# A change to a kernel

A Trainium2 kernel in Tile for eight cores. Each change is traced through the code before it is run; then its result is given, and at the end why.

## The inputs

From the reference program:

~~~python
D_MODEL = 1024
BATCH = 1
SEQ = 512
DEPTH = 1
CTX_LEN = 256
GRID_W = 64
EPS = 1e-6
DN_HEADS = 8
DN_DK = 128
DN_DV = 128
DN_QK = DN_HEADS * DN_DK
DN_V = DN_HEADS * DN_DV
DN_CONV = 3
DN_CHUNK = 64
ATTN_HEADS = 8
ATTN_KV_HEADS = 2
ATTN_GROUP = ATTN_HEADS // ATTN_KV_HEADS
ATTN_DH = 128
ATTN_Q = ATTN_HEADS * ATTN_DH
ATTN_KV = ATTN_KV_HEADS * ATTN_DH
Q_BLOCK = 128
ROPE_THETA = 10000.0
ROPE_FREQS = ATTN_DH // 4
FFN_HIDDEN = 2816
FFN_RES_WEIGHT = 0.5
N_MOD = 9
IN_SIZES = (2 * DN_QK + DN_V, DN_V, 4 * DN_HEADS, ATTN_Q, 2 * ATTN_KV, 2 * D_MODEL)
IN_W = 2 * DN_QK + DN_V + DN_V + 4 * DN_HEADS + ATTN_Q + 2 * ATTN_KV + 2 * D_MODEL
kernel_name = 'hybrid_deltanet_gqa_macaron_prefix_block'
_drawn_inputs = setup_float32
def setup_float32(seed: int = 0) -> dict:
    key = jax.random.key(0)
    ks = jax.random.split(key, 28)
    f32 = jnp.float32
    def nrm(i, shape, std):
        return std * jax.random.normal(ks[i], shape, f32)
    def gain(i, shape):
        return 1.0 + 0.1 * jax.random.normal(ks[i], shape, f32)
    dt = jnp.exp(jax.random.uniform(ks[15], (DEPTH, 2, DN_HEADS), f32, math.log(1e-3), math.log(1e-1)))
    return {
        'x': nrm(0, (BATCH, SEQ, D_MODEL), 1.0),
        'c': nrm(1, (BATCH, D_MODEL), 1.0),
        'ctx': nrm(2, (BATCH, CTX_LEN, D_MODEL), 1.0),
        'c_ctx': nrm(3, (D_MODEL,), 1.0),
        'w_mod': nrm(4, (DEPTH, D_MODEL, N_MOD * D_MODEL), 0.5 * D_MODEL ** -0.5),
        'b_mod': nrm(5, (DEPTH, N_MOD * D_MODEL), 0.01),
        'ffn1_pre': gain(6, (DEPTH, D_MODEL)),
        'ffn1_post': gain(7, (DEPTH, D_MODEL)),
        'ffn1_w_gu': nrm(8, (DEPTH, D_MODEL, 2 * FFN_HIDDEN), D_MODEL ** -0.5),
        'ffn1_w_down': nrm(9, (DEPTH, FFN_HIDDEN, D_MODEL), FFN_HIDDEN ** -0.5),
        'mix_pre': gain(10, (DEPTH, D_MODEL)),
        'mix_post': gain(11, (DEPTH, D_MODEL)),
        'w_in': nrm(12, (DEPTH, D_MODEL, IN_W), D_MODEL ** -0.5),
        'dn_conv': nrm(13, (DEPTH, DN_CONV, 2 * DN_QK + DN_V), DN_CONV ** -0.5),
        'dn_a_log': jnp.log(jax.random.uniform(ks[14], (DEPTH, 2, DN_HEADS), f32, 1.0, 16.0)),
        'dn_dt_bias': dt + jnp.log(-jnp.expm1(-dt)),
        'dn_out_norm': gain(16, (DEPTH, DN_DV)),
        'w_dn_out': nrm(17, (DEPTH, DN_V, D_MODEL), DN_V ** -0.5),
        'attn_q_norm': gain(18, (DEPTH, ATTN_DH)),
        'attn_k_norm': gain(19, (DEPTH, ATTN_DH)),
        'w_attn_out': nrm(20, (DEPTH, ATTN_Q, D_MODEL), ATTN_Q ** -0.5),
        'w_out': nrm(21, (DEPTH, D_MODEL, D_MODEL), D_MODEL ** -0.5),
        'ffn2_pre': gain(22, (DEPTH, D_MODEL)),
        'ffn2_post': gain(23, (DEPTH, D_MODEL)),
        'ffn2_w_gu': nrm(24, (DEPTH, D_MODEL, 2 * FFN_HIDDEN), D_MODEL ** -0.5),
        'ffn2_w_down': nrm(25, (DEPTH, FFN_HIDDEN, D_MODEL), FFN_HIDDEN ** -0.5),
    }
def setup_float32(seed=0):
    import zlib
    import numpy as np
    out = dict(_drawn_inputs(seed))
    spreads = {}
    factors = {'b_mod': 3.823,
     'ffn1_post': 3.426,
     'attn_q_norm': 8.0,
     'attn_k_norm': 8.0,
     'ffn2_pre': 2.87,
     'ffn2_post': 3.91,
     'dn_out_norm': 3.493}
    for name, (base, spread) in spreads.items():
        noise = np.random.default_rng([zlib.crc32(name.encode()), seed]).standard_normal(out[name].shape)
        drawn = base * np.exp(spread * noise) if base else spread * noise
        out[name] = jnp.asarray(drawn.astype(out[name].dtype))
    for name, factor in factors.items():
        out[name] = (out[name] * factor).astype(out[name].dtype)
    return out
def setup_inputs():
    return {k: jnp.asarray(v).astype(jnp.bfloat16) for k, v in setup_float32(0).items()}
~~~

## The kernel

This version passes the check below. Parts that the changes do not touch are left out, as marked.

~~~python
import math
import numpy as np
import ml_dtypes
import concourse.bass as bass
from concourse import mybir
AF = mybir.ActivationFunctionType
ALU = mybir.AluOpType
AX = mybir.AxisListType
BF = mybir.dt.bfloat16
F32 = mybir.dt.float32
G8 = [list(range(8))]
EPS = 1e-6
# ... lines 13 to 15 left out
GR = [("c", 32, 256, 0, 1), ("x", 48, 384, 32, 0), ("y", 16, 128, 80, 0)]
def input_shard_spec():
    return {}
def _tables():
# ... lines 20 to 29 left out
    for lv in range(7):
        s = 1 << lv
# ... lines 32 to 40 left out
    c1 = np.concatenate([ident, sel], 1)
# ... lines 42 to 48 left out
    return c1.astype(ml_dtypes.bfloat16), c2.astype(ml_dtypes.bfloat16), cs
def kernel(tc, ins, outs):
    nc = tc.nc
    V, A, T, PL, SP = nc.vector, nc.scalar, nc.tensor, nc.gpsimd, nc.sync
    pid = nc.partition_id()
    out = outs[0]
    c1n, c2n, csn = _tables()
    c1d = nc.inline_tensor(c1n, name="cst1")
# ... lines 57 to 59 left out
    def dep(a, b):
        tc.add_manual_dep(a.ins, b.ins.name, SYNC, reason="order")
    from contextlib import ExitStack
    es = ExitStack()
    with es:
        sb = es.enter_context(tc.sbuf_pool(name="sb", bufs=1))
# ... lines 66 to 72 stand in the diff
        def wt(shape, dt, name, bufs=2):
            return wk.tile(shape, dt, name=name, tag=name, bufs=bufs)
        c1 = st([128, 144], BF, "c1")
        c2 = st([128, 5 * 128 + 14 * 128], BF, "c2")
        cs = st([128, 2, 512], F32, "cs")
        ident = c1[:, 0:128]
        sel = c1[:, 128:144]
# ... lines 80 to 82 left out
        LM = c2[:, 640:640 + 14 * 128].rearrange("p (l d i) -> p l d i", l=7, d=2)
        early = st([128, 2816], BF, "early")
        xo = early[0:96, 0:1024]
        er = st([26, 128], BF, "er")
        fr = st([59, 128], BF, "fr")
# ... lines 88 to 90 left out
        def kv(t, k, n, o=0):
            return t[:, o:o + k * n].rearrange("p (k n) -> p k n", k=k)
        wm = kv(W1, 8, 1152)
        wat = kv(W1, 8, 1024)
        wgu2, wd2 = kv(W1, 8, 704), kv(W1, 3, 1024, 5632)
        wgu1, wd1 = kv(W2, 8, 704), kv(W2, 3, 1024, 5632)
        wdn = kv(W2, 8, 1024)
        win = W3[:].rearrange("p (k a n) -> p k a n", k=8, a=9)
        wou = kv(W3, 8, 1024)
        wba32 = st([128, 8, 32], BF, "wba32")
# ... lines 101 to 116 stand in the diff
            if len(loads) >= 3:
                dep(d, loads[-3])
            loads.append(d)
            return d
        def ld_gu(w, src):
            s = src[0].rearrange("(k p) n -> p k n", p=128)
            for kk in range(0, 8, 4):
                ld(w[:, kk:kk + 4, 0:HS], s[:, kk:kk + 4, bass.ds(pid * HS, HS)])
                ld(w[:, kk:kk + 4, HS:2 * HS], s[:, kk:kk + 4, bass.ds(pid * HS + HID, HS)])
        def ld_d(w, src):
            s = src[0]
            ld(w[:, 0:2, :], s[bass.ds(pid * HS, 256), :].rearrange("(h p) n -> p h n", p=128))
            ld(w[0:96, 2, :], s[bass.ds(pid * HS + 256, 96), :])
        ld_gu(wgu1, ins["ffn1_w_gu"])
        ld_d(wd1, ins["ffn1_w_down"])
        for k0 in range(0, 8, 2):
            ld(wm[:, k0:k0 + 2, 256:1152], wmd[:, k0:k0 + 2, bass.ds(pid * 896 + 2048, 896)])
        r0 = 0
# ... lines 135 to 141 stand in the diff
        for nm in ("ffn1_post", "mix_pre", "mix_post", "ffn2_pre", "ffn2_post"):
            ldrow(nm, 8, ins[nm][0].rearrange("(k p) -> k p", p=128))
        for q in range(3):
            ldrow("cv%d" % q, 3, ins["dn_conv"][0, :, bass.ds(pid * 128 + q * 1024, 128)])
        for nm in ("dn_out_norm", "attn_q_norm", "attn_k_norm"):
            ldrow(nm, 1, ins[nm][0:1, :])
        ld(c2[:], c2d[:, :])
        wi = ins["w_in"][0].rearrange("(k p) n -> p k n", p=128)
        kvh = pid // 4
        cols = {"q": pid * 128, "k": pid * 128 + 1024, "v": pid * 128 + 2048, "z": pid * 128 + 3072,
                "qa": pid * 128 + 4128, "ka": kvh * 128 + 5152, "va": kvh * 128 + 5408}
        WI = {"k": 0, "v": 1, "ka": 2, "va": 3, "q": 4, "z": 5, "qa": 6, "g0": 7, "g1": 8}
        for nm in ("k", "v"):
# ... lines 155 to 162 stand in the diff
        ld(win[:, 4:8, 7:9, :].rearrange("p k a n -> p k (a n)"), wi[:, 4:8, bass.ds(pid * 256 + 5664, 256)])
        ld(cs[:].rearrange("p a t -> p (a t)"), csd[:, :])
        def ld_out(w, nm):
            s = ins[nm][0].rearrange("(r p) n -> p r n", p=128)
# ... lines 167 to 169 left out
        V.tensor_copy(out=idf[:], in_=ident[0:4, 0:4])
# ... lines 171 to 176 left out
        onesd = st([128, 128], BF, "onesd")
        V.memset(onesd[:], 1.0 / 128)
        onesk = st([128, 128], BF, "onesk")
        V.memset(onesk[:], 128.0)
        epsc = st([128, 1], F32, "epsc")
        V.memset(epsc[:], EPS)
        epsq = st([128, 1], F32, "epsq")
        V.memset(epsq[:], EPS * 128)
        epsl = epsc
        A.preload_act_table_set("natural_log_exp_and_others")
        agx = [st([128, 8, 8, g[1]], BF, "agx" + g[0]) for g in GR]
# ... lines 188 to 191 left out
        rc1 = st([128, 8, 3, 64], BF, "rc1")
        rc2 = st([128, 8, 64], BF, "rc2")
        R2 = st([128, 6144], BF, "R2")
        agh2 = R2[:, 0:4096].rearrange("p (R c t) -> p R c t", R=8, c=8)
        h0s = [kv(R2, 8, g[2], o) for g, o in zip(GR, (0, 2048, 5120))]
        rcw = [rcv[j][:] for j in range(4)]
        fin = [rcv[4][:], rcv[5][:], R2[:, 4096:5120], R2[:, 5120:6144]]
        shared = [t[:] for t in (*agx, md0, md1, *rcv, rc1, rc2, R2)]
        cc = es.enter_context(tc.collective(replica_groups=G8, shared_outs=shared, sems=25))
        semi = [0]
        def xchg(dst, src, **how):
            s = cc.sems[semi[0]]
            semi[0] += 1
            inc = cc.remote_dma_broadcast_einops(dst, src, remote_sem=s, **how)
            cc.wait_inc(s, inc, acquire=[dst])
        pe = bank("B", BF)
        T.transpose(pe[:, 0:26], er[:], ident[0:26, 0:26])
        eT = st([128, 26], F32, "eT")
        V.tensor_copy(out=eT[:], in_=pe[:, 0:26])
        sg = st([128, 16], F32, "sg")
        A.activation(out=sg[:], in_=eT[:, 0:16], func=AF.Exp, scale=-1.0)
        A.activation(out=sg[:], in_=sg[:], func=AF.Ln, bias=1.0)
        A.activation(out=sg[:], in_=sg[:], func=AF.Exp, scale=-1.0)
        csT = st([128, 2, 8], BF, "csT")
        V.tensor_tensor(out=csT[:].rearrange("p v k -> p (v k)"), in0=sg[:], in1=eT[:, 0:16], op=ALU.mult)
        pm = bank("B")
# ... lines 218 to 221 left out
        V.tensor_tensor(out=m0[:], in0=pm[:, 0:4].rearrange("p (b v) -> p b v", b=2),
                        in1=eT[:, 16:18].unsqueeze(2).broadcast_to([128, 2, 2]), op=ALU.add)
        xT = st([128, 8, 96], BF, "xT")
        px = bank("B", BF)
# ... lines 226 to 228 left out
        V.tensor_copy(out=xT[:], in_=pxv)
        sqx = kv(early, 8, 96, 1024)
        A.activation(out=sqx, in_=pxv, func=AF.Square)
        def rstd(sq, n, ones, eps, nm, K=8):
            p = bank("B")
            for k in range(K):
                T.matmul(p[:, 0:n], lhsT=ones[:], rhs=sq[k], start=(k == 0), stop=(k == K - 1))
            r = wt([128, 512], F32, "rst")
            A.activation(out=r[:, 0:n], in_=p[:, 0:n], func=AF.Ln, bias=eps[:])
            A.activation(out=r[:, 0:n], in_=r[:, 0:n], func=AF.Exp, scale=-0.5)
            return r
        r = rstd([sqx[:, c, :] for c in range(8)], 96, onesm, epsc, "r0")
        for gi, (gn, n, N, o0, mv) in enumerate(GR):
            xh = kv(early, 8, n, 1792 + o0 * 8)
            V.tensor_tensor(out=xh, in0=xT[:, :, o0:o0 + n], in1=r[:, o0:o0 + n].unsqueeze(1).broadcast_to([128, 8, n]), op=ALU.mult)
            xchg(agx[gi][:], xh, repeat="R p c t -> S p R c t")
            if gi == 0:
                xchg(md0[:], m0[:], repeat="R p b v -> S p R b v")
        md0v = md0[:].rearrange("p R b v -> p (R b) v")
        sc1 = st([128, 8, 2], F32, "sc1")
        V.tensor_scalar_add(out=sc1[:], in0=md0v[:, 8:16, :], scalar1=1.0)
# ... lines 250 to 257 stand in the diff
                    T.matmul(pb[0:hs, 0:N], lhsT=w[:, k, HS + h0:HS + h0 + hs], rhs=rhs(k), start=(k == 0), stop=(k == 7))
                e = wt([128, 512], F32, "f32t", 4)
                A.activation(out=e[0:hs, 0:N], in_=pa[0:hs, 0:N], func=AF.Exp, scale=-1.0)
                A.activation(out=e[0:hs, 0:N], in_=e[0:hs, 0:N], func=AF.Ln, bias=1.0)
                A.activation(out=e[0:hs, 0:N], in_=e[0:hs, 0:N], func=AF.Exp, scale=-1.0)
# ... lines 263 to 271 stand in the diff
                    V.tensor_copy(out=y[:, 0:512], in_=p[:])
                else:
                    A.copy(out=y[:, 512:1024], in_=p[:])
            xchg(dst, y[:], rearrange="R (S t) f -> S (R t) f")
        def reduce_to(p, rc, o0, n):
            for c in range(8):
                T.matmul(p[:, c, o0:o0 + 16], lhsT=rc[:, c * 128:c * 128 + 128], rhs=sel, start=True, stop=True)
# ... lines 279 to 285 stand in the diff
            V.tensor_tensor(out=t[:, :, 0:n], in0=yv, in1=r[:, 0:n].unsqueeze(1).broadcast_to([128, 8, n]), op=ALU.mult)
# ... lines 287 to 293 stand in the diff
            V.tensor_tensor(out=t[:, :, 0:n], in0=xv, in1=r[:, 0:n].unsqueeze(1).broadcast_to([128, 8, n]), op=ALU.mult)
            V.tensor_tensor(out=t[:, :, 0:n], in0=t[:, :, 0:n], in1=bc8(sc, n), op=ALU.mult)
            V.tensor_tensor(out=hout, in0=t[:, :, 0:n], in1=bc8(sh, n), op=ALU.add)
        actb = st([128, 2304], BF, "actb")
        act1 = [kv(actb, 3, g[2], o) for g, o in zip(GR, (0, 768, 1920))]
        def gu_group(gi):
            gn, n, N, o0, mv = GR[gi]
            J = n // 16
            for c in range(8):
                src = agx[gi][:, :, c, :].rearrange("p R (j t) -> p j R t", t=16)
                dst = h0s[gi][:, c, :].rearrange("p (j R t) -> p j R t", j=J, t=16)
                V.tensor_scalar(out=dst, in0=src, scalar1=sc1[:, c, mv:mv + 1], scalar2=md0v[:, c, mv:mv + 1], op0=ALU.mult, op1=ALU.add)
            ffn_gu(wgu1, lambda k: h0s[gi][:, k, :], N, act1[gi])
        TJ = [0, 2, 5, 6]
        def down_group(gi):
# ... lines 309 to 315 stand in the diff
            for k in range(8):
                T.matmul(pm2[:, 2 * b:2 * b + 2], lhsT=wm[:, k, 256 + b * 128:384 + b * 128], rhs=csT[:, :, k], start=(k == 0), stop=(k == 7))
        pf = bank("B", BF)
        T.transpose(pf[:, 0:59], fr[:], ident[0:59, 0:59])
        fT = st([128, 59], F32, "fT")
        V.tensor_copy(out=fT[:], in_=pf[:, 0:59])
        m1 = st([128, 7, 2], F32, "m1")
        V.tensor_tensor(out=m1[:], in0=pm2[:, 0:14].rearrange("p (b v) -> p b v", b=7),
                        in1=fT[:, 0:7].unsqueeze(2).broadcast_to([128, 7, 2]), op=ALU.add)
        ld_out(wat, "w_attn_out")
        xchg(md1[:], m1[:], repeat="R p b v -> S p R b v")
# ... lines 327 to 329 left out
        def fcol(nm):
            return fT[:, frow[nm]:frow[nm] + 8].unsqueeze(2).broadcast_to([128, 8, 2])
        def mk_scale(i, nm, mode, name):
            t = st([128, 8, 2], F32, name)
            if mode == "one":
                V.tensor_scalar_add(out=t[:], in0=mod(i), scalar1=1.0)
                V.tensor_tensor(out=t[:], in0=t[:], in1=fcol(nm), op=ALU.mult)
            else:
                V.scalar_tensor_tensor(out=t[:], in0=mod(i), scalar=mode, in1=fcol(nm), op0=ALU.mult, op1=ALU.mult)
# ... lines 339 to 345 left out
        def post_group(gi):
            gn, n, N, o0, mv = GR[gi]
            py = bank("B")
            pv = py[:].rearrange("p (c t) -> p c t", c=8)[:, :, 0:n]
            for j in range(n // 16):
                reduce_to(pv, rcv[TJ[gi] + j], j * 16, n)
            norm_res(pv, n, onesm, gp1[:, :, mv], xT[:, :, o0:o0 + n], x1T[:, :, o0:o0 + n], "p1" + gn)
# ... lines 353 to 365 stand in the diff
        for q in range(3):
            for j in range(3):
                V.tensor_scalar(out=dg[:, q * 3 + j, :], in0=ident, scalar1=fT[:, frow["cv%d" % q] + j:frow["cv%d" % q] + j + 1], scalar2=None, op0=ALU.mult)
        nA = st([128, 2], F32, "nA")
        A.activation(out=nA[:], in_=alg[:], func=AF.Exp)
        V.tensor_scalar(out=nA[:], in0=nA[:], scalar1=-1.0, scalar2=None, op0=ALU.mult)
        dtf = st([128, 2], F32, "dtf")
        V.tensor_copy(out=dtf[:], in_=dtb[:])
        uc = kv(early, 2, 258)
        ux = kv(early, 3, 514, 516)
        V.memset(uc[:, :, 0:1], 0.0)
        V.memset(uc[:, :, 257:258], 0.0)
# ... lines 378 to 391 stand in the diff
            p = bank(tag)
            for k in range(8):
                T.matmul(p[:, 0:N], lhsT=win[:, k, WI[nm], :], rhs=agh[gi][:, :, k, :], start=(k == 0), stop=(k == 7))
            return p
        def proj_ba(gi):
            N = GR[gi][2]
# ... lines 398 to 400 left out
            V.tensor_copy(out=bas[:, AOFF[gi]:AOFF[gi] + N], in_=p[0:4, 0:N])
        def proj_kvq(gi):
            N = GR[gi][2]
            for i, nm in enumerate(("k", "v") if gi == 0 else ("k", "v", "q")):
                p = proj(gi, nm)
                if gi == 0:
                    d = uc[:, i, 1:257]
                else:
                    o = 1 + AOFF[gi] - 256
                    d = ux[:, i, o:o + N]
# ... lines 411 to 414 left out
        def permuted(buf, gi, extra=None):
# ... lines 416 to 433 stand in the diff
                T.transpose(q[:, t * 128:t * 128 + 128], vf[:, t * 128:t * 128 + 128], ident)
            V.tensor_copy(out=vat[:, t0:t0 + nt, :].rearrange("p t d -> p (t d)"), in_=q[:, 0:N])
        def sigm(src, N, dst, bufs=2):
            A.activation(out=dst, in_=src, func=AF.Exp, scale=-1.0)
            A.activation(out=dst, in_=dst, func=AF.Ln, bias=1.0)
            A.activation(out=dst, in_=dst, func=AF.Exp, scale=-1.0)
        def proj_rest(gi):
# ... lines 441 to 449 stand in the diff
            V.scalar_tensor_tensor(out=zs[:, o:o + N], in0=e[:, 0:N], scalar=fT[:, frow["dn_out_norm"]:frow["dn_out_norm"] + 1], in1=p[:, 0:N], op0=ALU.mult, op1=ALU.mult)
            for i in range(2):
                p = proj(gi, "g%d" % i)
                e = wt([128, 512], F32, "f32t", 4)
                A.activation(out=e[:, 0:N], in_=p[:, 0:N], func=AF.Exp, scale=-1.0)
                A.activation(out=e[:, 0:N], in_=e[:, 0:N], func=AF.Ln, bias=1.0)
                A.activation(out=permuted(snd1[:, :, 1 + i, :], gi), in_=e[:, 0:N].rearrange("p (S t) -> p S t", S=8), func=AF.Exp, scale=-1.0)
        def batch_pre(bi, u, off, x):
            R = {}
            nq = 3 if x else 2
            pc0 = bank("A")
            pc1 = bank("A")
            def conv(p, o, i, q):
                for j in range(3):
                    T.matmul(p[:, o:o + 256], lhsT=dg[:, q * 3 + j, :], rhs=u[:, i, off + j:off + j + 256], start=(j == 0), stop=(j == 2))
            conv(pc0, 0, 0, 1)
            w0 = 256
            if x:
                conv(pc0, 256, 2, 0)
                w0 = 512
# ... lines 470 to 488 stand in the diff
                A.activation(out=rf[:, 256:512], in_=pn[:, 256:512], func=AF.Ln, bias=epsq[:])
            A.activation(out=rk[:, 0:w0], in_=rf[:, 0:w0], func=AF.Exp, scale=-0.5)
            kq = wt([128, 512], BF, "dnkq")
            V.tensor_tensor(out=kq[:, 0:w0], in0=s[:, 0:w0], in1=rk[:, 0:w0], op=ALU.mult)
            R["kT"] = kq[:, 0:256].rearrange("p (t i) -> p t i", t=2)
            R["qT"] = kq[:, 256:512].rearrange("p (t i) -> p t i", t=2)
            R["vT"] = vT[:].rearrange("p (t i) -> p t i", t=2)
            return R
        def batch_gates(off):
            R = {}
            pb = bank("B")
            for t in range(2):
                T.transpose(pb[:, 4 * t:4 * t + 4], bas[:, off + t * 128:off + t * 128 + 128], idf[:])
            pbv = pb[:, 0:8].rearrange("p (t m d) -> p t m d", t=2, m=2)
# ... lines 503 to 505 left out
            V.tensor_tensor(out=gx[:], in0=pbv[:, :, 1, :], in1=dtf[:].unsqueeze(1).broadcast_to([128, 2, 2]), op=ALU.add)
            ab = wt([128, 2, 2], F32, "g_ab")
            V.scalar_tensor_tensor(out=ab[:], in0=gx[:], scalar=-1.0, in1=gx[:], op0=ALU.mult, op1=ALU.max)
            A.activation(out=ab[:], in_=ab[:], func=AF.Exp, scale=-1.0)
# ... lines 510 to 512 left out
            V.tensor_tensor(out=gb[:], in0=gx[:], in1=nA[:].unsqueeze(1).broadcast_to([128, 2, 2]), op=ALU.mult)
            pg = bank("B")
# ... lines 515 to 535 left out
            pd = bank("B")
            for t in range(2):
                for d in range(2):
# ... lines 539 to 557 stand in the diff
                        T.matmul(p[:, o:o + 128], lhsT=col[:, t, d:d + 1].broadcast_to([128, 128]), rhs=ident, start=True, stop=True)
# ... lines 559 to 579 stand in the diff
            V.tensor_tensor(out=kdc[:], in0=bcd(ptv[:, :, 1, :]), in1=sc(g["kd"]), op=ALU.mult)
# ... lines 581 to 593 stand in the diff
            T.matmul(pY[:].rearrange("p (q i) -> p q i", q=4), lhsT=ident, rhs=id4, start=True, stop=False, skip_group_check=True)
            T.matmul(pY[:], lhsT=ident, rhs=LTm[0][:].rearrange("p t d i -> p (t d i)"), start=False, stop=True, skip_group_check=True)
# ... lines 596 to 601 stand in the diff
            V.tensor_copy(out=Yf, in_=pY[:])
            for lv in range(1, 7):
                pP = bank("B")
                for q, (t, d) in enumerate(prob):
                    T.matmul(pP[:, q * 128:q * 128 + 128], lhsT=LTm[lv][:, t, d, :], rhs=X[:, t, d, :], start=True, stop=True)
# ... lines 607 to 610 left out
                last = lv == 6
                for q, (t, d) in enumerate(prob):
                    o = q * 128
                    if not last:
                        T.matmul(pX[:, o:o + 128], lhsT=Y[:, t, d, :], rhs=Pm[:, t, d, :], start=False, stop=True, skip_group_check=True)
                    T.matmul(pY[:, o:o + 128], lhsT=Pm[:, t, d, :], rhs=Y[:, t, d, :], start=False, stop=True, skip_group_check=True)
# ... lines 617 to 645 stand in the diff
                    T.matmul(pQ[:, o:o + 128], lhsT=uw[:, t, d, 1, :], rhs=AT[:, t, d, :], start=False, stop=True)
# ... lines 647 to 653 stand in the diff
            T.matmul(p[:, 0:128], lhsT=R["kdc"][:, t, d, :], rhs=R["uw"][:, t, d, 0, :], start=True, stop=(S is None))
            if S is None:
                V.tensor_copy(out=Sn[:], in_=p[:, 0:128])
            else:
                T.matmul(p[:, 0:128], lhsT=R["GT"][:, t, d, :], rhs=S[:], start=False, stop=True)
                V.scalar_tensor_tensor(out=Sn[:], in0=S[:], scalar=R["dc"][:, t, d:d + 1], in1=p[:, 0:128], op0=ALU.mult, op1=ALU.add)
            return Sn
        kTr = st([128, 768], BF, "kTr")
        qTr = st([128, 512], BF, "qTr")
        def rope(dst, xw, r, c0, N):
            pr = bank("B")
            T.matmul(pr[:, 0:N], lhsT=rotT, rhs=xw, start=True, stop=True)
            t1 = wt([128, 512], F32, "f32t", 4)
            PL.tensor_tensor(out=t1[:, 0:N], in0=xw, in1=cs[:, 0, c0:c0 + N], op=ALU.mult)
            t2 = wt([128, 512], F32, "f32t", 4)
# ... lines 669 to 688 stand in the diff
            T.matmul(p0[:], lhsT=qTr[:, j * 128:j * 128 + 128], rhs=kTr[:, 0:512], start=True, stop=True)
            T.matmul(p1[:, 0:256], lhsT=qTr[:, j * 128:j * 128 + 128], rhs=kTr[:, 512:768], start=True, stop=True)
            mx = wt([128, 4], F32, "amx")
            V.reduce_max(out=mx[:, 0:1], in_=p0[:], axis=AX.X)
            V.reduce_max(out=mx[:, 1:2], in_=p1[:, 0:256], axis=AX.X)
# ... lines 694 to 697 left out
            A.activation(out=pr[:, 0:512], in_=p0[:], func=AF.Exp, scale=SC, bias=mx[:, 3:4], accum_out=sm[:, 0:1])
            A.activation(out=pr[:, 512:768], in_=p1[:, 0:256], func=AF.Exp, scale=SC, bias=mx[:, 3:4], accum_out=sm[:, 1:2])
            V.tensor_tensor(out=sm[:, 2:3], in0=sm[:, 0:1], in1=sm[:, 1:2], op=ALU.add)
# ... lines 701 to 711 stand in the diff
        def attn_out():
            p = bank("A")
            for k in range(6):
# ... lines 715 to 751 stand in the diff
        SB = [Sb]
        for R, t in ((R1, 1), (R1, 0), (R0, 1)):
            SB.append(step(R, t, 1, SB[-1]))
# ... lines 755 to 761 stand in the diff
            o = po[:, j * 128:j * 128 + 128]
            T.matmul(o, lhsT=R["uw"][:, t, 0, 0, :], rhs=R["AT"][:, t, 0, :], start=True, stop=False)
# ... lines 764 to 777 stand in the diff
                for k in range(8):
                    T.matmul(p[:, c * 64:c * 64 + 64], lhsT=w[:, k, c * 128:c * 128 + 128], rhs=rhs(k), start=(k == 0), stop=(k == 7))
            return p[:].rearrange("p (c t) -> p c t", c=8)
        pya = mm64(wat, lambda k: rc1[:, k, 0, :])
        mg = wt([128, 512], F32, "f32t", 4)[:].rearrange("p (c t) -> p c t", c=8)
        gv = rc1[:, :, 1:3, :]
        for rr in range(4):
            V.tensor_tensor(out=mg[:, 2 * rr:2 * rr + 2, :], in0=gv[:, 4 + rr], in1=pya[:, 2 * rr:2 * rr + 2, :], op=ALU.mult)
        ld_gu(wgu2, ins["ffn2_w_gu"])
        ld_d(wd2, ins["ffn2_w_down"])
        pyd = mm64(wdn, lambda k: rc2[:, k, :])
# ... lines 789 to 800 stand in the diff
        for hf in range(2):
# ... lines 802 to 804 left out
        for j in range(4):
            py = bank("B")
# ... lines 807 to 809 left out
            norm_res(pv, 16, onesm, gp3[:, :, 0], x2T[:, :, j * 16:j * 16 + 16], x3[:], "pf")
# ... lines 811 to 817 stand in the diff
            if j < 3:
# ... lines 819 to 823 left out
            SP.dma_start(out=dst, in_=fin[j])
~~~

## The check

Each version is built for the chip and then run in the instruction-level simulator with its race detector on. The run must end, and the outputs must be finite and agree with the reference within bounds. A version can fail by a data race, a semaphore race, a deadlock, NaN or inf, wrong values, a read of memory that it has not written, or a refusal by the build. The simulator fills memory that was never written with NaN and refuses most reads of bytes that still belong to an earlier tile. Tile gives a tile its slot at its first write; tiles of one tag take their slots in the order in which the code first writes them, while other ready work may be reordered; a deadlock over slots is found when the kernel is built.

## Change 1, to the kernel above

~~~diff
--- before.py
+++ after.py
@@ -66,7 +66,7 @@
         wk = es.enter_context(tc.sbuf_pool(name="wk", bufs=2))
         ps = es.enter_context(tc.psum_pool(name="ps", bufs=1))
         def bank(tag, dt=F32):
-            n = {"A": 3, "B": 3, "X": 2}[tag]
+            n = {"A": 2, "B": 2, "X": 4}[tag]
             return ps.tile([128, 512 if dt == F32 else 1024], dt, tag=tag, bufs=n, name="ps" + tag)
         def st(shape, dt, name):
             return sb.tile(shape, dt, name=name)
@@ -101,16 +101,16 @@
         wba = st([128, 8, 4], BF, "wba")
         dtb = st([128, 2], BF, "dtb")
         alg = st([128, 2], BF, "alg")
-        SP.dma_start(out=c1[:], in_=c1d[:, :])
         SP.dma_start(out=early[0:32, 0:1024], in_=ins["ctx"][0, bass.ds(pid * 32, 32), :])
         SP.dma_start(out=early[32:80, 0:1024], in_=ins["x"][0, bass.ds(pid * 48, 48), :])
         SP.dma_start(out=early[80:96, 0:1024], in_=ins["x"][0, bass.ds(pid * 16 + 384, 16), :])
+        A.dma_start(out=c1[:], in_=c1d[:, :])
         A.dma_start(out=er[0:8, :], in_=ins["c"][0].rearrange("(k p) -> k p", p=128))
         A.dma_start(out=er[8:16, :], in_=ins["c_ctx"].rearrange("(k p) -> k p", p=128))
-        A.dma_start(out=er[16:18, :], in_=ins["b_mod"][0, bass.ds(pid * 256, 256)].rearrange("(k p) -> k p", p=128))
-        A.dma_start(out=er[18:26, :], in_=ins["ffn1_pre"][0].rearrange("(k p) -> k p", p=128))
         wmd = ins["w_mod"][0].rearrange("(k p) n -> p k n", p=128)
         SP.dma_start(out=wm[:, :, 0:256], in_=wmd[:, :, bass.ds(pid * 256, 256)])
+        A.dma_start(out=er[18:26, :], in_=ins["ffn1_pre"][0].rearrange("(k p) -> k p", p=128))
+        A.dma_start(out=er[16:18, :], in_=ins["b_mod"][0, bass.ds(pid * 256, 256)].rearrange("(k p) -> k p", p=128))
         loads = []
         def ld(o, i):
             d = SP.dma_start(out=o, in_=i)
@@ -135,7 +135,7 @@
         frow = {}
         def ldrow(name, n, src):
             nonlocal r0
-            A.dma_start(out=fr[r0:r0 + n, :], in_=src)
+            SP.dma_start(out=fr[r0:r0 + n, :], in_=src)
             frow[name] = r0
             r0 += n
         ldrow("b", 7, ins["b_mod"][0, bass.ds(pid * 896 + 2048, 896)].rearrange("(k p) -> k p", p=128))
@@ -155,8 +155,8 @@
             ld(win[:, :, WI[nm], :], wi[:, :, bass.ds(cols[nm], 128)])
         ld(wba32[:], wi[:, :, 4096:4128])
         with nc.allow_non_contiguous_dma(reason="tiny"):
-            A.dma_start(out=dtb[:], in_=ins["dn_dt_bias"][0, :, bass.ds(pid, 1)].rearrange("a b -> (a b)").partition_broadcast(128))
-            A.dma_start(out=alg[:], in_=ins["dn_a_log"][0, :, bass.ds(pid, 1)].rearrange("a b -> (a b)").partition_broadcast(128))
+            SP.dma_start(out=dtb[:], in_=ins["dn_dt_bias"][0, :, bass.ds(pid, 1)].rearrange("a b -> (a b)").partition_broadcast(128))
+            SP.dma_start(out=alg[:], in_=ins["dn_a_log"][0, :, bass.ds(pid, 1)].rearrange("a b -> (a b)").partition_broadcast(128))
         for nm in ("ka", "va", "q", "z", "qa"):
             ld(win[:, :, WI[nm], :], wi[:, :, bass.ds(cols[nm], 128)])
         ld(win[:, 0:4, 7:9, :].rearrange("p k a n -> p k (a n)"), wi[:, 0:4, bass.ds(pid * 256 + 5664, 256)])
@@ -250,8 +250,9 @@
         V.tensor_tensor(out=sc1[:], in0=sc1[:], in1=eT[:, 18:26].unsqueeze(2).broadcast_to([128, 8, 2]), op=ALU.mult)
         def ffn_gu(w, rhs, N, act):
             for h, (h0, hs) in enumerate(HT):
-                pa = bank("A")
-                pb = bank("A")
+                tg = "XA"[h % 2]
+                pa = bank(tg)
+                pb = bank(tg)
                 for k in range(8):
                     T.matmul(pa[0:hs, 0:N], lhsT=w[:, k, h0:h0 + hs], rhs=rhs(k), start=(k == 0), stop=(k == 7))
                 for k in range(8):
@@ -263,9 +264,9 @@
                 V.tensor_tensor(out=e[0:hs, 0:N], in0=e[0:hs, 0:N], in1=pa[0:hs, 0:N], op=ALU.mult)
                 V.tensor_tensor(out=act[0:hs, h, 0:N], in0=e[0:hs, 0:N], in1=pb[0:hs, 0:N], op=ALU.mult)
         def ffn_down(w, act, j, dst):
-            y = wt([128, 1024], BF, "ysend", 2)
+            y = wt([128, 1024], BF, "ysend", 4)
             for hf in range(2):
-                p = bank("A")
+                p = bank("X")
                 for h, (h0, hs) in enumerate(HT):
                     T.matmul(p[:], lhsT=act[0:hs, h, j * 128:j * 128 + 128], rhs=w[0:hs, h, hf * 512:hf * 512 + 512], start=(h == 0), stop=(h == 2))
                 if hf == 0:
@@ -279,7 +280,7 @@
         def bc8(ap, n):
             return ap.unsqueeze(2).broadcast_to([128, 8, n])
         def norm_res(yv, n, ones, gcol, xres, xnew, nm):
-            sq = wt([128, 512], BF, "b1", 5)[:].rearrange("p (c t) -> p c t", c=8)
+            sq = wt([128, 512], BF, "b1", 7)[:].rearrange("p (c t) -> p c t", c=8)
             A.activation(out=sq[:, :, 0:n], in_=yv, func=AF.Square)
             r = rstd([sq[:, c, 0:n] for c in range(8)], n, ones, epsc, nm)
             t = wt([128, 512], F32, "f32t", 4)[:].rearrange("p (c t) -> p c t", c=8)
@@ -287,7 +288,7 @@
             V.tensor_tensor(out=t[:, :, 0:n], in0=t[:, :, 0:n], in1=bc8(gcol, n), op=ALU.mult)
             V.tensor_tensor(out=xnew, in0=t[:, :, 0:n], in1=xres, op=ALU.add)
         def norm_mod(xv, n, sc, sh, hout, nm):
-            sq = wt([128, 512], BF, "b1", 5)[:].rearrange("p (c t) -> p c t", c=8)
+            sq = wt([128, 512], BF, "b1", 7)[:].rearrange("p (c t) -> p c t", c=8)
             A.activation(out=sq[:, :, 0:n], in_=xv, func=AF.Square)
             r = rstd([sq[:, c, 0:n] for c in range(8)], n, onesm, epsc, nm)
             t = wt([128, 512], F32, "f32t", 4)[:].rearrange("p (c t) -> p c t", c=8)
@@ -309,7 +310,6 @@
             for j in range(GR[gi][1] // 16):
                 ffn_down(wd1, act1[gi], j, rcv[TJ[gi] + j][:])
         gu_group(0)
-        gu_group(1)
         down_group(0)
         pm2 = bank("B")
         for b in range(7):
@@ -353,13 +353,13 @@
             hs = st([128, 8, n], BF, "hs" + gn)
             norm_mod(x1T[:, :, o0:o0 + n], n, sc2[:, :, mv], mod(3)[:, :, mv], hs[:], "p2" + gn)
             xchg(agh[gi][:], hs[:], repeat="R p c t -> S p R c t")
-        gu_group(2)
+        gu_group(1)
         post_group(0)
         down_group(1)
+        gu_group(2)
         down_group(2)
         ld_out(wdn, "w_dn_out")
         post_group(1)
-        post_group(2)
         V.tensor_copy(out=wba[:].rearrange("p k m -> p (k m)"),
                       in_=wba32[:].rearrange("p k (m h) -> p (k m) h", h=8)[:, :, bass.ds(pid, 1)].rearrange("p q h -> p (q h)"))
         dg = st([128, 9, 128], BF, "dg")
@@ -378,14 +378,10 @@
         V.memset(ux[:, :, 0:1], 0.0)
         V.memset(ux[:, :, 513:514], 0.0)
         bas = st([4, 768], F32, "bas")
-        xq = st([128, 512], BF, "xq")
-        sqq = st([128, 512], BF, "sqq")
-        xk = st([128, 768], BF, "xk")
-        sqk = st([128, 768], BF, "sqk")
         vat = st([128, 6, 128], BF, "vat")
         zs = st([128, 512], BF, "zs")
-        snd1 = st([128, 8, 3, 64], BF, "snd1")
-        snd2 = st([128, 8, 64], BF, "snd2")
+        snd1 = actb[:, 0:1536].rearrange("p (S a t) -> p S a t", S=8, a=3)
+        snd2 = kv(actb, 8, 64, 1536)
         AOFF = [0, 256, 640]
         def proj(gi, nm, tag="A"):
             N = GR[gi][2]
@@ -416,18 +412,28 @@
             n = GR[gi][1]
             t0 = 0 if gi == 1 else 48
             return buf[:, :, t0:t0 + n]
+        def proj_norm(gi, nm, gain):
+            N = GR[gi][2]
+            p = proj(gi, nm)
+            xw = wt([128, 512], BF, "b1", 7)
+            sq = wt([128, 512], BF, "b1", 7)
+            A.activation(out=xw[:, 0:N], in_=p[:, 0:N], func=AF.Copy, scale=fT[:, frow[gain]:frow[gain] + 1])
+            A.activation(out=sq[:, 0:N], in_=p[:, 0:N], func=AF.Square)
+            return xw, rstd([sq[:, 0:N]], N, onesd, epsc, "ak", K=1)
         def proj_ka(gi):
             N = GR[gi][2]
             o = AOFF[gi]
-            p = proj(gi, "ka")
-            A.activation(out=xk[:, o:o + N], in_=p[:, 0:N], func=AF.Copy, scale=fT[:, frow["attn_k_norm"]:frow["attn_k_norm"] + 1])
-            A.activation(out=sqk[:, o:o + N], in_=p[:, 0:N], func=AF.Square)
+            xw, r = proj_norm(gi, "ka", "attn_k_norm")
+            if gi == 0:
+                V.tensor_tensor(out=kTr[:, 0:N], in0=xw[:, 0:N], in1=r[:, 0:N], op=ALU.mult)
+            else:
+                rope(kTr[:, o:o + N], xw[:, 0:N], r[:, 0:N], o - 256, N)
         def proj_va(gi):
             N = GR[gi][2]
             t0 = AOFF[gi] // 128
             nt = N // 128
             p = proj(gi, "va")
-            vf = wt([128, 512], BF, "b1", 5)
+            vf = wt([128, 512], BF, "b1", 7)
             A.copy(out=vf[:, 0:N], in_=p[:, 0:N])
             q = bank("B", BF)
             for t in range(nt):
@@ -441,9 +447,8 @@
             N = GR[gi][2]
             n = GR[gi][1]
             o = AOFF[gi] - 256
-            p = proj(gi, "qa")
-            A.activation(out=xq[:, o:o + N], in_=p[:, 0:N], func=AF.Copy, scale=fT[:, frow["attn_q_norm"]:frow["attn_q_norm"] + 1])
-            A.activation(out=sqq[:, o:o + N], in_=p[:, 0:N], func=AF.Square)
+            xw, r = proj_norm(gi, "qa", "attn_q_norm")
+            rope(qTr[:, o:o + N], xw[:, 0:N], r[:, 0:N], o, N)
             p = proj(gi, "z")
             e = wt([128, 512], F32, "f32t", 4)
             sigm(p[:, 0:N], N, e[:, 0:N])
@@ -470,19 +475,19 @@
             conv(pc1, 0, 1, 2)
             e = wt([128, 512], F32, "f32t", 4)
             sigm(pc0[:, 0:w0], w0, e[:, 0:w0])
-            s = wt([128, 512], BF, "b1", 5)
+            s = wt([128, 512], BF, "b1", 7)
             V.tensor_tensor(out=s[:, 0:w0], in0=e[:, 0:w0], in1=pc0[:, 0:w0], op=ALU.mult)
             e2 = wt([128, 512], F32, "f32t", 4)
             sigm(pc1[:, 0:256], 256, e2[:, 0:256])
             vT = wt([128, 256], BF, "dnv")
             V.tensor_tensor(out=vT[:], in0=e2[:, 0:256], in1=pc1[:, 0:256], op=ALU.mult)
-            sq = wt([128, 512], BF, "b1", 5)
+            sq = wt([128, 512], BF, "b1", 7)
             A.activation(out=sq[:, 0:w0], in_=s[:, 0:w0], func=AF.Square)
             pn = bank("B")
             T.matmul(pn[:, 0:256], lhsT=ones1[:], rhs=sq[:, 0:256], start=True, stop=True)
             if x:
                 T.matmul(pn[:, 256:512], lhsT=onesk[:], rhs=sq[:, 256:512], start=True, stop=True)
-            rk = wt([128, 512], BF, "b1", 5)
+            rk = wt([128, 512], BF, "b1", 7)
             rf = wt([128, 512], F32, "f32t", 4)
             A.activation(out=rf[:, 0:256], in_=pn[:, 0:256], func=AF.Ln, bias=epsc[:])
             if x:
@@ -539,19 +544,18 @@
                     o = (2 * t + d) * 128
                     T.matmul(pd[:, o:o + 128], lhsT=gb[:, t, d:d + 1].broadcast_to([128, 128]), rhs=U[d], start=True, stop=False)
                     T.matmul(pd[:, o:o + 128], lhsT=ident, rhs=MK[d], start=False, stop=True)
-            E = wt([128, 2, 2, 128], BF, "g_E", 1)
+            E = wt([128, 2, 2, 128], BF, "g_E", 2)
             for t in range(2):
                 for d in range(2):
                     o = (2 * t + d) * 128
                     A.activation(out=E[:, t, d, :], in_=pd[:, o:o + 128], func=AF.Exp, bias=ngc[:, t, d:d + 1])
             R.update(be=be, nbe=nbe, kd=kd, dc=dc, nbb=nbb, egb=egb, E=E)
             return R
-        def batch_solve(bi, S, g, x):
-            R = {}
+        def batch_solve(S, g, x, R):
             kT, vT, qT = S["kT"], S["vT"], S["qT"]
             E = g["E"]
             def rowbc(col):
-                p = bank("B")
+                p = bank("X")
                 for t in range(2):
                     for d in range(2):
                         o = (2 * t + d) * 128
@@ -559,21 +563,21 @@
                 return p[:].rearrange("p (t d i) -> p t d i", t=2, d=2)
             def bcd(ap):
                 return ap.unsqueeze(2).broadcast_to([128, 2, 2, 128])
-            kb = wt([128, 512], BF, "b1", 5)[:].rearrange("p (t d i) -> p t d i", t=2, d=2)
+            kb = wt([128, 512], BF, "b1", 7)[:].rearrange("p (t d i) -> p t d i", t=2, d=2)
             V.tensor_tensor(out=kb, in0=rowbc(g["nbb"]), in1=bcd(kT), op=ALU.mult)
-            pG = bank("B")
+            pG = bank("X")
             for t in range(2):
                 T.matmul(pG[:, t * 256:t * 256 + 256], lhsT=kT[:, t, :], rhs=kb[:, t].rearrange("p d i -> p (d i)"), start=True, stop=True)
-            LT = wt([128, 512], BF, "b1", 5)[:].rearrange("p (t d i) -> p t d i", t=2, d=2)
+            LT = wt([128, 512], BF, "b1", 7)[:].rearrange("p (t d i) -> p t d i", t=2, d=2)
             V.tensor_tensor(out=LT, in0=pG[:].rearrange("p (t d i) -> p t d i", t=2, d=2), in1=E[:], op=ALU.mult)
-            pt = bank("B", BF)
+            pt = bank("X", BF)
             for t in range(2):
                 T.transpose(pt[:, t * 256:t * 256 + 128], vT[:, t, :], ident)
                 T.transpose(pt[:, t * 256 + 128:t * 256 + 256], kT[:, t, :], ident)
             ptv = pt[:, 0:512].rearrange("p (t a i) -> p t a i", t=2, a=2)
             def sc(col):
                 return col[:].unsqueeze(3).broadcast_to([128, 2, 2, 128])
-            vk = wt([128, 2, 2, 2, 128], BF, "d_vk", 1)
+            vk = wt([128, 2, 2, 2, 128], BF, "d_vk", 2)
             kdc = wt([128, 2, 2, 128], BF, "d_kdc", 3)
             V.tensor_tensor(out=vk[:, :, :, 0, :], in0=bcd(ptv[:, :, 0, :]), in1=sc(g["be"]), op=ALU.mult)
             V.tensor_tensor(out=vk[:, :, :, 1, :], in0=bcd(ptv[:, :, 1, :]), in1=sc(g["nbe"]), op=ALU.mult)
@@ -581,13 +585,13 @@
             LTf = None
             LTm = []
             for lv in range(7):
-                m = wt([128, 2, 2, 128], BF, "d_LM", 3)
-                PL.tensor_tensor(out=m[:], in0=LT, in1=LM[:, lv].unsqueeze(1).broadcast_to([128, 2, 2, 128]), op=ALU.mult)
+                m = wt([128, 2, 2, 128], BF, "d_LM", 6)
+                (V if lv < 2 or not x else PL).tensor_tensor(out=m[:], in0=LT, in1=LM[:, lv].unsqueeze(1).broadcast_to([128, 2, 2, 128]), op=ALU.mult)
                 LTm.append(m)
             pX = bank("X")
             pY = bank("X")
-            X = wt([128, 2, 2, 128], BF, "d_X", 1)
-            Y = wt([128, 2, 2, 128], BF, "d_Y", 1)
+            X = wt([128, 2, 2, 128], BF, "d_X", 2)
+            Y = wt([128, 2, 2, 128], BF, "d_Y", 2)
             prob = [(t, d) for t in range(2) for d in range(2)]
             id4 = ident.unsqueeze(1).broadcast_to([128, 4, 128])
             T.matmul(pX[:].rearrange("p (q i) -> p q i", q=4), lhsT=ident, rhs=id4, start=True, stop=False, skip_group_check=True)
@@ -596,6 +600,7 @@
             for q, (t, d) in enumerate(prob):
                 o = q * 128
                 T.matmul(pX[:, o:o + 128], lhsT=LTm[0][:, t, d, :], rhs=ident, start=False, stop=True, skip_group_check=True)
+            yield
             Xf = X[:].rearrange("p t d i -> p (t d i)")
             Yf = Y[:].rearrange("p t d i -> p (t d i)")
             A.copy(out=Xf, in_=pX[:])
@@ -617,29 +622,30 @@
                 if not last:
                     A.copy(out=Xf, in_=pX[:])
                 V.tensor_copy(out=Yf, in_=pY[:])
+                yield
             uw = wt([128, 2, 2, 2, 128], BF, "d_uw", 3)
             for t in range(2):
-                p = bank("B")
+                p = bank("X")
                 for d in range(2):
                     T.matmul(p[:, d * 256:d * 256 + 256], lhsT=Y[:, t, d, :], rhs=vk[:, t, d].rearrange("p a i -> p (a i)"), start=True, stop=True)
                 f = uw[:, t].rearrange("p d a i -> p (d a i)")
                 A.copy(out=f[:, 0:256], in_=p[:, 0:256])
                 V.tensor_copy(out=f[:, 256:512], in_=p[:, 256:512])
-            pGT = bank("B")
+            pGT = bank("X")
             for q, (t, d) in enumerate(prob):
                 T.matmul(pGT[:, q * 128:q * 128 + 128], lhsT=uw[:, t, d, 1, :], rhs=kdc[:, t, d, :], start=True, stop=True)
             GT = wt([128, 2, 2, 128], BF, "d_GT", 3)
             A.copy(out=GT[:].rearrange("p t d i -> p (t d i)"), in_=pGT[:])
             R.update(uw=uw, GT=GT, kdc=kdc, dc=g["dc"])
             if x:
-                pq = bank("B")
+                pq = bank("X")
                 for t in range(2):
                     T.matmul(pq[:, t * 128:t * 128 + 128], lhsT=kT[:, t, :], rhs=qT[:, t, :], start=True, stop=True)
                 AT = wt([128, 2, 2, 128], BF, "d_AT", 2)
                 V.tensor_tensor(out=AT[:], in0=bcd(pq[:, 0:256].rearrange("p (t i) -> p t i", t=2)), in1=E[:], op=ALU.mult)
-                qd = wt([128, 512], BF, "b1", 5)[:].rearrange("p (t d i) -> p t d i", t=2, d=2)
+                qd = wt([128, 512], BF, "b1", 7)[:].rearrange("p (t d i) -> p t d i", t=2, d=2)
                 V.tensor_tensor(out=qd, in0=rowbc(g["egb"]), in1=bcd(qT), op=ALU.mult)
-                pQ = bank("B")
+                pQ = bank("X")
                 for q, (t, d) in enumerate(prob):
                     o = q * 128
                     T.matmul(pQ[:, o:o + 128], lhsT=ident, rhs=qd[:, t, d, :], start=True, stop=False)
@@ -647,7 +653,7 @@
                 Qp = wt([128, 2, 2, 128], BF, "d_Qp", 2)
                 A.copy(out=Qp[:].rearrange("p t d i -> p (t d i)"), in_=pQ[:])
                 R.update(AT=AT, Qp=Qp)
-            return R
+            yield
         def step(R, t, d, S):
             Sn = wt([128, 128], BF, "d_S%d" % d, 6)
             p = bank("B")
@@ -669,20 +675,8 @@
             V.tensor_tensor(out=t2[:, 0:N], in0=pr[:, 0:N], in1=cs[:, 1, c0:c0 + N], op=ALU.mult)
             PL.tensor_tensor(out=t1[:, 0:N], in0=t1[:, 0:N], in1=t2[:, 0:N], op=ALU.add)
             V.tensor_tensor(out=dst, in0=t1[:, 0:N], in1=r, op=ALU.mult)
-        def attn_qk(gi):
-            N = GR[gi][2]
-            o = AOFF[gi]
-            r = rstd([sqk[:, o:o + N]], N, onesd, epsc, "ak", K=1)
-            if gi == 0:
-                V.tensor_tensor(out=kTr[:, 0:N], in0=xk[:, 0:N], in1=r[:, 0:N], op=ALU.mult)
-            else:
-                rope(kTr[:, o:o + N], xk[:, o:o + N], r[:, 0:N], o - 256, N)
-                o -= 256
-                r = rstd([sqq[:, o:o + N]], N, onesd, epsc, "aq", K=1)
-                rope(qTr[:, o:o + N], xq[:, o:o + N], r[:, 0:N], o, N)
         SC = 128 ** -0.5
-        pTr = st([128, 3072], BF, "pT")
-        pT = kv(pTr, 6, 512)
+        pT = kv(R2, 6, 512)
         def attn_tile(j):
             p0 = bank("A")
             p1 = bank("A")
@@ -701,11 +695,11 @@
             V.reciprocal(out=sm[:, 3:4], in_=sm[:, 2:3])
             di = wt([128, 128], BF, "adi")
             V.tensor_scalar(out=di[:], in0=ident, scalar1=sm[:, 3:4], scalar2=None, op0=ALU.mult)
-            q0 = bank("A")
+            q0 = bank("X")
             for b in range(4):
                 T.matmul(q0[:, b * 128:b * 128 + 128], lhsT=pr[:, b * 128:b * 128 + 128], rhs=di[:], start=True, stop=True)
             A.copy(out=pT[:, 0:4, j * 128:j * 128 + 128], in_=q0[:].rearrange("p (b q) -> p b q", b=4))
-            q1 = bank("A")
+            q1 = bank("X")
             for b in range(2):
                 T.matmul(q1[:, b * 128:b * 128 + 128], lhsT=pr[:, 512 + b * 128:640 + b * 128], rhs=di[:], start=True, stop=True)
             V.tensor_copy(out=pT[:, 4:6, j * 128:j * 128 + 128], in_=q1[:, 0:256].rearrange("p (b q) -> p b q", b=2))
@@ -715,37 +709,38 @@
                 T.matmul(p[:], lhsT=vat[:, k, :], rhs=pT[:, k, :], start=(k == 0), stop=(k == 5))
             for gi, (a, b) in ((1, (0, 384)), (2, (384, 512))):
                 A.copy(out=permuted(snd1[:, :, 0, :], gi), in_=p[:, a:b].rearrange("p (S t) -> p S t", S=8))
+        def run(*gens):
+            gens = list(gens)
+            while gens:
+                gens = [g for g in gens if next(g, "end") != "end"]
+        def solve(off, u, uo, x):
+            R = {}
+            ga = batch_gates(off)
+            pre = batch_pre("", u, uo, x)
+            return R, batch_solve(pre, ga, x, R)
         proj_ba(0)
         proj_kvq(0)
-        proj_ka(0)
-        proj_va(0)
-        ga = batch_gates(0)
-        pre = batch_pre("c", uc, 0, False)
-        Rc = batch_solve("c", pre, ga, False)
+        Rc, gen = solve(0, uc, 0, False)
+        run(gen)
         Sf = step(Rc, 0, 0, None)
         Sf = step(Rc, 1, 0, Sf)
         Sb = step(Rc, 1, 1, None)
         Sb = step(Rc, 0, 1, Sb)
-        attn_qk(0)
+        proj_ka(0)
+        proj_va(0)
+        post_group(2)
         proj_ba(1)
         proj_kvq(1)
-        ga = batch_gates(256)
-        pre = batch_pre("x0", ux, 0, True)
-        R0 = batch_solve("x0", pre, ga, True)
+        R0, gen0 = solve(256, ux, 0, True)
         proj_ba(2)
         proj_kvq(2)
-        ga = batch_gates(512)
-        pre = batch_pre("x1", ux, 256, True)
-        R1 = batch_solve("x1", pre, ga, True)
-        proj_ka(1)
-        proj_va(1)
-        proj_rest(1)
-        proj_ka(2)
-        proj_va(2)
-        proj_rest(2)
+        R1, gen1 = solve(512, ux, 256, True)
+        run(gen0, gen1)
+        for gi in (1, 2):
+            proj_ka(gi)
+            proj_va(gi)
+            proj_rest(gi)
         ld_out(wou, "w_out")
-        attn_qk(1)
-        attn_qk(2)
         SF = [Sf]
         for R, t in ((R0, 0), (R0, 1), (R1, 0)):
             SF.append(step(R, t, 0, SF[-1]))
@@ -755,7 +750,7 @@
         for j in range(4):
             attn_tile(j)
         attn_out()
-        xchg(rc1[:], snd1[:], rearrange="R p S a t -> S p R a t")
+        xchg(rc1[:], snd1, rearrange="R p S a t -> S p R a t")
         po = bank("B")
         for j in range(4):
             R, t = (R0, j) if j < 2 else (R1, j - 2)
@@ -764,14 +759,14 @@
             T.matmul(o, lhsT=R["uw"][:, t, 1, 0, :], rhs=R["AT"][:, t, 1, :], start=False, stop=False)
             T.matmul(o, lhsT=SF[j][:], rhs=R["Qp"][:, t, 0, :], start=False, stop=False)
             T.matmul(o, lhsT=SB[3 - j][:], rhs=R["Qp"][:, t, 1, :], start=False, stop=True)
-        sqo = wt([128, 512], BF, "b1", 5)
+        sqo = wt([128, 512], BF, "b1", 7)
         A.activation(out=sqo[:], in_=po[:], func=AF.Square)
         r = rstd([sqo[:]], 512, onesd, epsc, "ro", K=1)
         V.tensor_tensor(out=zs[:], in0=zs[:], in1=r[:], op=ALU.mult)
         for gi, (a, b) in ((1, (0, 384)), (2, (384, 512))):
-            V.tensor_tensor(out=permuted(snd2[:], gi), in0=po[:, a:b].rearrange("p (S t) -> p S t", S=8),
+            V.tensor_tensor(out=permuted(snd2, gi), in0=po[:, a:b].rearrange("p (S t) -> p S t", S=8),
                             in1=zs[:, a:b].rearrange("p (S t) -> p S t", S=8), op=ALU.mult)
-        xchg(rc2[:], snd2[:], rearrange="R p S t -> S p R t")
+        xchg(rc2[:], snd2, rearrange="R p S t -> S p R t")
         def mm64(w, rhs, tag="B"):
             p = bank(tag)
             for c in range(8):
@@ -789,12 +784,12 @@
         mg2 = wt([128, 512], F32, "f32t", 4)[:].rearrange("p (c t) -> p c t", c=8)
         for rr in range(4):
             V.tensor_tensor(out=mg2[:, 2 * rr:2 * rr + 2, :], in0=gv[:, rr], in1=pyd[:, 2 * rr:2 * rr + 2, :], op=ALU.mult)
-        mgb = kv(pTr, 8, 64)
+        mgb = kv(R2, 8, 64, 4096)
         V.tensor_tensor(out=mgb, in0=mg, in1=mg2, op=ALU.add)
         py = mm64(wou, lambda k: mgb[:, k, :])
         x2T = st([128, 8, 64], F32, "x2T")
         norm_res(py, 64, onesm, gm[:, :, 0], x1T[:, :, 32:96], x2T[:], "pm")
-        h2 = kv(pTr, 8, 64, 512)
+        h2 = kv(R2, 8, 64, 4608)
         norm_mod(x2T[:], 64, sc3[:, :, 0], mod(6)[:, :, 0], h2, "pm2")
         xchg(agh2, h2, repeat="R p c t -> S p R c t")
         act2 = [kv(actb, 3, 256, 768 * i) for i in range(2)]
@@ -811,7 +806,7 @@
             pt = bank("B", BF)
             for c in range(8):
                 T.transpose(pt[0:16, c * 128:c * 128 + 128], x3[:, c, :], ident)
-            fs = wt([128, 1024], BF, "ysend", 2)
+            fs = wt([128, 1024], BF, "ysend", 4)
             V.tensor_copy(out=fs[0:16, 0:512], in_=pt[0:16, 0:512])
             A.copy(out=fs[0:16, 512:1024], in_=pt[0:16, 512:1024])
             xchg(fin[j], fs[0:16, :], repeat="R p f -> S (R p) f")
~~~

### Trace

**Step 1. Hunks in order.**
- `bank`: PSUM banks become A 2, B 2, X 4.
- Input loads: `c1` moves to the ACT queue and the order changes. `ldrow`, `dtb` and `alg` move to SP.
- `ffn_gu` takes pairs from X, A, X. `ffn_down` takes X, and `ysend` goes 2→4.
- `b1` goes 5→7 at every printed use.
- `gu_group` calls are reordered, and `post_group(2)` moves after the context solve.
- `xq`, `sqq`, `xk`, `sqk`, `snd1`, `snd2` and `pTr` lose their own tiles. `snd1` and `snd2` become views of `actb`; `pT`, `mgb` and `h2` become views of `R2`.
- `proj_norm` is new. `proj_ka` and `proj_rest` call `rope` directly, and `attn_qk` is gone.
- `g_E`, `d_vk`, `d_X` and `d_Y` go 1→2, and `d_LM` goes 3→6.
- `batch_solve` is a generator with yields, and its scratch banks except `pP` move from B to X. Mask products go to V or PL.
- `attn_tile` takes `q0` and `q1` from X.
- `run` and `solve` are new. The two x solves interleave through `run(gen0, gen1)`.

**Step 2. Space.** PSUM holds 2 + 2 + 4 = 8 banks, the eight of each partition. In SBUF, the removed tiles free 1024 + 1024 + 1536 + 1536 + 3072 + 1024 + 6144 = 15360 bytes per partition. Growth is `ysend` 4096, `b1` 2048, `g_E` 1024, `d_vk` 2048, `d_LM` 3072, and `d_X` with `d_Y` 2048, in all 14336. The total falls by 1024 bytes.

**Step 3. Loads.** `c1` is still written before its first use in `T.transpose(pe[:, 0:26], er[:], ident[0:26, 0:26])`, and Tile records that read. The `er` rows 0:8, 8:16, 16:18 and 18:26 are all still written. The moved loads are plain copies issued from SP, which the Trainium skill lists among the legal hardware-generated DMAs.

**Step 4. FFN banks and order.** In `ffn_gu`, h=0 holds two X, h=1 two A and h=2 two X, so each pair fits. `post_group(0)` reads `rcv[0]` and `rcv[1]`, filled by `down_group(0)` before it. `post_group(2)` runs after `down_group(2)` and before `proj_ba(2)`, the first printed read of `agh[2]`. Calls to `xchg` keep their number, and every core walks the same order.

**Step 5. `R2` against remote writes.** Can another core's `agh2` land in R2[0:4096] while `pT` at R2[0:3072] is still read here? That core must first receive this core's `rc1` part, sent from `snd1`, whose attention part is copied after `attn_out` has read `pT`. The wait `cc.wait_inc(s, inc, acquire=[dst])` closes this. `mgb` and `h2` lie in 4096:5120, which is `fin[2]`. A remote `fin[2]` follows `rcw` contributions from every core, and each of those followed receipt of this core's `h2`. No overlap remains.

**Step 6. `actb`.** `snd1` covers 0:1536 and `snd2` covers 1536:2048, over `act1`, whose readers are the earlier `ffn_down` matmuls and are tracked. `act2` rewrites 0:1536 only after `agh2` from all cores, which needs their receipt of this core's `snd1`.

**Step 7. `proj_norm`, `rope`.** `kTr`, `qTr` and `rope` exist before the first call. At gi=1 the slice is kTr[256:640] with cosine offset 0; at gi=2 it is kTr[640:768] with offset 384. Both match the removed `attn_qk`. PL reads `xw` and `cs` from SBUF only, so the rule that GpSimd cannot touch PSUM holds.

**Step 8. Generator and X banks.** `run` advances each generator once per round: round 1 to the first yield, rounds 2 to 7 for lv 1 to 6, round 8 for the tail. In round 1 `pX` and `pY` of gen0 hold two X banks; gen1's `rowbc`, `pG` and `pt` pass through the other two, then its `pX` and `pY` hold them. That is exactly four, with no further X tile until both have finished lv 6. Slots come from a free pool, so this closes.

**Step 9. `d_LM` with one generator.** `for lv in range(7)` writes seven tiles against `m = wt([128, 2, 2, 128], BF, "d_LM", 6)`. Tiles m0 to m5 fill six slots. m6 waits for m0, whose readers are the start matmuls `LTm[0]` into `pX` and `pY`; these need nothing from m6. For Rc alone this closes.

**Step 10. `d_LM` with two generators.** Write order is m0..m6 of gen0, then n0..n6 of gen1, all in round 1. After m6 takes m0's slot, the live tiles are m1..m6, all six slots. n0 therefore needs one of them back, and the first to be freed is m1, read by gen0's lv 1: `T.matmul(pP[...], lhsT=LTm[lv][:, t, d, :], rhs=X[:, t, d, :], ...)`. Is that reachable? Gen0's lv 1 needs its own `X`, `Y`, m1 and a B bank, and ready work may pass the blocked n0. So n0 gets m1's slot.

n1 then needs a second slot. The remaining holders are m2..m6 and n0. m2 is read at gen0's lv 2, m3 at lv 3, and so on. n0 cannot precede n1 out either unless all its reads are done: the starting `pX`/`pY` matmuls of gen1 read n0, and they can run once n0 is written.

**Step 11. Correction to step 10.** n0 does free its slot after those start matmuls, before any later gen0 level. So n1 can take the slot of n0 without m2. That removes the simple cycle at n1, and the next tile must be traced.

**Step 12. n2 and beyond.** Holders are now n1 and m2..m6, six slots. n2 needs m2 (gen0 lv 2) or n1 (gen1 lv 1). Gen1's lv 1 needs n1, which is present; gen0's lv 2 `pP` comes after gen1's lv 1 `pP` in tag B, and that can run. So lv 1 of gen1 frees n1, n2 takes it; gen0 lv 2 frees m2, n3 takes that. At each level the two reads return two slots, so n4 and n5 follow at the next, and n6 after. Gen1's lv 2 finds n2, lv 3 finds n3, lv 4 finds n4, lv 5 finds n5, lv 6 finds n6. The suspected loop does not close.

**Step 13. Can the start matmuls of gen1 really run early?** The `pX` and `pY` banks were shown free in step 8, and `pt` was consumed by V before. But n0's write is on V (`lv < 2`), with gen0's lv 1 copies `V.tensor_copy(out=Yf, in_=pY[:])` also on V. Those follow gen0's matmuls, and nothing in them needs n0. Writes n2..n6 sit on PL, behind no gen0 work other than m2..m6, already placed. In `batch_solve`, `vk`, `d_X` and `d_Y` have two slots, one per generator, Rc having finished.

**Step 14. Other pairs.** `E`, `dnkq` and `dnv` have two slots for two live solves. `kdc`, `uw` and `GT` have three, enough for Rc, R0 and R1. `b1` with seven: `kb`, `LT` and short-lived tiles; gen0's and gen1's `LT` are held until n6, and the later `qd` tiles come after. The `Pm` tag and several gate tiles stand in omitted lines, so their counts are not judged.

**Step 15. Weighing.** The riskiest new access is the second solver's seven mask tiles in six slots. It closes because the start matmuls with `LTm[0]` release n0 and each level releases one tile per solver. The `R2` reuse closes through the `rc1` and `rcw` waits. No printed line leads to a fault, so a pass is forecast, with slot deadlock the main remaining doubt.

Verdict before the run: it passes the check (chance of passing: 77 in 100).

### Result

The version passed the check.

## Why change 1 passed

A near version deadlocked:

~~~text
concourse.bass_interp.DeadlockException: Deadlock detected!
Tile g_E_1415 (needed by I-1416, InstActivation from kernel.py::551) is waiting for a slot of tag 'g_E' (without tag= or offset=, a tile's tag is its name) of pool 'wk' (bufs=1); all of that tag's slots are held by g_E_1288.
Tile psA_1883 (needed by I-1884, InstMatmult from kernel.py::390) is waiting for a slot of tag 'A' of pool 'ps' (bufs=2); all of that tag's slots are held by psA_1841, psA_1867.
Tile psX_1539 (needed by I-1543, InstMatmult from kernel.py::598) is waiting for a slot of tag 'X' of pool 'ps' (bufs=4); all of that tag's slots are held by psX_1491, psX_1492, psX_1509, psX_1538.
[cut]
~~~

From that version to this one:

~~~diff
--- before.py
+++ after.py
@@ -545,5 +545,5 @@
                     T.matmul(pd[:, o:o + 128], lhsT=gb[:, t, d:d + 1].broadcast_to([128, 128]), rhs=U[d], start=True, stop=False)
                     T.matmul(pd[:, o:o + 128], lhsT=ident, rhs=MK[d], start=False, stop=True)
-            E = wt([128, 2, 2, 128], BF, "g_E", 1)
+            E = wt([128, 2, 2, 128], BF, "g_E", 2)
             for t in range(2):
                 for d in range(2):
~~~

The easiest place to break is `g_E`. `solve(512, ux, 256, True)` calls `batch_gates`, which writes the second x `E` before `run(gen0, gen1)`. The first `E` stays live until the tail of gen0, where `AT` reads `in1=E[:]`.

With one slot the wait closes on itself, by the stated rule that tiles of one tag are first written in code order. E of gen1 waits for `AT` of gen0, which comes after gen0's six levels. After the first yield the generators alternate, so gen0's lv 2 `pP` (tag B) follows gen1's lv 1 `pP`. That one reads `LTm[1]`, made from `LT`, and `LT` of gen1 is the product of `pG` and its `E`.

The near run names the first link: `g_E_1415` waits with `bufs=1`, the slot held by `g_E_1288`. Its X line fits: psX_1539 is likely gen1's `pY`, with psX_1491 and psX_1492 likely gen0's `pX` and `pY`, psX_1509 gen1's `pG` and psX_1538 its `pX`. The B part is not in the printed message.

`E = wt([128, 2, 2, 128], BF, "g_E", 2)` gives each solve its own slot. The old order needed one, since each `batch_solve` finished before the next `batch_gates`. The near version yields no program.

On a chip. No chip run of this version is shown, and a pass in the simulator leaves that open.

The trace in hindsight. The forecast was right. The deciding fact is one clause in step 14: "`E`, `dnkq` and `dnv` have two slots for two live solves". It is correct, but the cycle behind one slot was not traced, and step 15 calls the mask tiles the riskiest access.

Step 3 is false: "its first use in `T.transpose(pe[:, 0:26]`". `V.tensor_copy(out=idf[:], in_=ident[0:4, 0:4])` reads `c1` earlier. Its "The moved loads are plain copies issued from SP" is also false for `c1`, which moved to ACT. Step 14 is false: "gen0's and gen1's `LT` are held until n6". Gen0's `LT` is last read for m6.

Step 4 is false in calling `proj_ba(2)` "the first printed read of `agh[2]`": any read in `proj_ba` stands in left-out lines, and the first printed one is in `proj`, called by `proj_kvq(2)`. The byte sums 15360 and 14336 recount. The pass settles the slot doubt for the tags left unjudged, `Pm` included.

To carry over. When two solves that ran one after the other are interleaved, count the slots of every tile live in both, up to its last reader, and follow the code order of the shared PSUM tags between them.
